# Softmax denominators and final scaling in the second block's attention, with small tidying of a semaphore and a memset

A Trainium2 kernel in raw Bass, reviewed for correctness before it was run.

## The reference

~~~python
import math
import jax, jax.numpy as jnp
from jax import lax
import numpy as np
D_MODEL = 1024
BATCH = 1
SEQ = 1024
DEPTH = 1
HEAD_DIM = 64
DIL_GROUPS = ((128, 1), (512, 4), (2048, 16))
N_DIL_GROUPS = 3
A_HEADS_PER_GROUP = 4
A_HEADS = N_DIL_GROUPS * A_HEADS_PER_GROUP
A_WIDTH = A_HEADS * HEAD_DIM
A_OUT = A_HEADS_PER_GROUP * HEAD_DIM
SB_HEADS = 8
SB_WIDTH = SB_HEADS * HEAD_DIM
BLOCK = 128
ROPE_THETA = 10000.0
MEM_LEN = 256
X_HEADS = 4
X_HEAD_DIM = 128
X_WIDTH = X_HEADS * X_HEAD_DIM
D_FF = ((8 * D_MODEL // 3 + 127) // 128) * 128
CONV_WIDTH = 3
EPS = 1e-6
IN_COLS = 3 * A_WIDTH + 3 * SB_WIDTH + 2 * D_MODEL
def rms_norm(x, g):
    xf = x.astype(jnp.float32)
    y = xf * lax.rsqrt(jnp.mean(xf * xf, axis=-1, keepdims=True) + EPS)
    return (y * g.astype(jnp.float32)).astype(x.dtype)
def rope(x, pos):
    dh = x.shape[-1]
    half = dh // 2
    inv_freq = 1.0 / (ROPE_THETA ** (jnp.arange(half, dtype=jnp.float32) * (2.0 / dh)))
    ang = pos.astype(jnp.float32)[:, None] * inv_freq[None, :]
    cos = jnp.cos(ang)[None, :, None, :]
    sin = jnp.sin(ang)[None, :, None, :]
    xf = x.astype(jnp.float32)
    x1, x2 = xf[..., :half], xf[..., half:]
    out = jnp.concatenate([x1 * cos - x2 * sin, x2 * cos + x1 * sin], axis=-1)
    return out.astype(x.dtype)
def local_window_attn(q, k, v, n_back):
    n, L, dh = q.shape
    nb = -(-L // BLOCK)
    lp = nb * BLOCK
    pad = lp - L
    qp = jnp.pad(q.astype(jnp.float32), ((0, 0), (0, pad), (0, 0)))
    kp = jnp.pad(k.astype(jnp.float32), ((0, 0), (BLOCK, pad), (0, 0)))
    vp = jnp.pad(v.astype(jnp.float32), ((0, 0), (BLOCK, pad), (0, 0)))
    qb = qp.reshape(n, nb, BLOCK, dh)
    kb = jnp.concatenate([kp[:, :lp].reshape(n, nb, BLOCK, dh),
                          kp[:, BLOCK:].reshape(n, nb, BLOCK, dh)], axis=2)
    vb = jnp.concatenate([vp[:, :lp].reshape(n, nb, BLOCK, dh),
                          vp[:, BLOCK:].reshape(n, nb, BLOCK, dh)], axis=2)
    s = jnp.einsum('nbqd,nbkd->nbqk', qb, kb) * (dh ** -0.5)
    a_idx = jnp.arange(BLOCK)[:, None]
    c_idx = jnp.arange(2 * BLOCK)[None, :]
    dist = a_idx - c_idx + BLOCK
    kpos = jnp.arange(nb)[:, None, None] * BLOCK + c_idx[None] - BLOCK
    mask = ((dist >= 0) & (dist <= n_back))[None] & (kpos >= 0)
    s = jnp.where(mask[None], s, -jnp.inf)
    lse = jax.nn.logsumexp(s, axis=-1)
    p = jnp.exp(s - lse[..., None])
    o = jnp.einsum('nbqk,nbkd->nbqd', p, vb)
    return o.reshape(n, lp, dh)[:, :L], lse.reshape(n, lp)[:, :L]
def dilated_group(q, k, v, dilation, n_back):
    b, s, h, dh = q.shape
    L = s // dilation
    def split(t):
        return t.reshape(b, L, dilation, h, dh).transpose(0, 3, 2, 1, 4).reshape(b * h * dilation, L, dh)
    o, lse = local_window_attn(split(q), split(k), split(v), n_back)
    o = o.reshape(b, h, dilation, L, dh).transpose(0, 3, 2, 1, 4).reshape(b, s, h, dh)
    lse = lse.reshape(b, h, dilation, L).transpose(0, 3, 2, 1).reshape(b, s, h)
    return o, lse
def dilated_mixture(q, k, v):
    b, s = q.shape[0], q.shape[1]
    outs, lses = [], []
    for g, (window, dilation) in enumerate(DIL_GROUPS):
        sl = slice(g * A_HEADS_PER_GROUP, (g + 1) * A_HEADS_PER_GROUP)
        o, l = dilated_group(q[:, :, sl], k[:, :, sl], v[:, :, sl], dilation, window // dilation)
        outs.append(o)
        lses.append(l)
    o = jnp.stack(outs, axis=0)
    wts = jax.nn.softmax(jnp.stack(lses, axis=0), axis=0)
    y = jnp.sum(wts[..., None] * o, axis=0)
    return y.reshape(b, s, A_OUT)
def stick_breaking(q, k, v):
    b, s, h, dh = q.shape
    nb = s // BLOCK
    qf = q.astype(jnp.float32) * (dh ** -0.5)
    kf = k.astype(jnp.float32)
    vf = v.astype(jnp.float32)
    qb = qf.reshape(b, nb, BLOCK, h, dh).transpose(1, 0, 3, 2, 4)
    kpos = jnp.arange(s)
    def block(args):
        qblk, t0 = args
        z = jnp.einsum('bhqd,bshd->bhqs', qblk, kf)
        tq = t0 + jnp.arange(BLOCK)
        mask = kpos[None, :] < tq[:, None]
        log_keep = jnp.where(mask, jax.nn.log_sigmoid(-z), 0.0)
        after = lax.cumsum(log_keep, axis=3, reverse=True) - log_keep
        a = jnp.where(mask, jnp.exp(jax.nn.log_sigmoid(z) + after), 0.0)
        return jnp.einsum('bhqs,bshd->bhqd', a, vf)
    o = lax.map(block, (qb, jnp.arange(nb) * BLOCK))
    return o.transpose(1, 0, 3, 2, 4).reshape(b, s, h * dh)
def memory_cross_attn(n, m, w_xq, w_xkv, w_xo):
    b, s, _ = n.shape
    ml = m.shape[1]
    q = (n @ w_xq).reshape(b, s, X_HEADS, X_HEAD_DIM)
    kv = m @ w_xkv
    k = kv[..., :X_WIDTH].reshape(b, ml, X_HEADS, X_HEAD_DIM)
    v = kv[..., X_WIDTH:].reshape(b, ml, X_HEADS, X_HEAD_DIM)
    sc = jnp.einsum('bshd,bmhd->bhsm', q.astype(jnp.float32), k.astype(jnp.float32)) * (X_HEAD_DIM ** -0.5)
    p = jax.nn.softmax(sc, axis=-1)
    o = jnp.einsum('bhsm,bmhd->bshd', p, v.astype(jnp.float32)).reshape(b, s, X_WIDTH)
    return o.astype(n.dtype) @ w_xo
def conv_gated_mlp(n, w_up, conv_w, conv_b, w_down):
    u = n @ w_up
    c = u.shape[-1]
    u = lax.conv_general_dilated(
        u, conv_w.astype(u.dtype)[:, None, :], window_strides=(1,),
        padding=[(CONV_WIDTH - 1, 0)], dimension_numbers=('NWC', 'WIO', 'NWC'),
        feature_group_count=c) + conv_b.astype(u.dtype)
    gate, val = u[..., :D_FF], u[..., D_FF:]
    return (jax.nn.silu(gate) * val) @ w_down
def first_inputs(seed: int = 0) -> dict:
    key = jax.random.key(seed)
    ks = jax.random.split(key, 20)
    f32 = jnp.float32
    def w(k, shape, fan_in):
        return jax.random.normal(k, shape, f32) * (fan_in ** -0.5)
    def gain(k, shape):
        return 1.0 + 0.02 * jax.random.normal(k, shape, f32)
    L = DEPTH
    return {
        "x": jax.random.normal(ks[0], (BATCH, SEQ, D_MODEL), f32),
        "mem": jax.random.normal(ks[1], (BATCH, MEM_LEN, D_MODEL), f32),
        "ln_mix_g": gain(ks[2], (L, D_MODEL)),
        "w_in": w(ks[3], (L, D_MODEL, IN_COLS), D_MODEL),
        "b_gate": 0.02 * jax.random.normal(ks[4], (L, 2 * D_MODEL), f32),
        "w_branch_a": w(ks[5], (L, A_OUT, D_MODEL), A_OUT),
        "w_branch_b": w(ks[6], (L, SB_WIDTH, D_MODEL), SB_WIDTH),
        "w_out": w(ks[7], (L, D_MODEL, D_MODEL), D_MODEL),
        "ln_x_g": gain(ks[8], (L, D_MODEL)),
        "ln_mem_g": gain(ks[9], (L, D_MODEL)),
        "w_xq": w(ks[10], (L, D_MODEL, X_WIDTH), D_MODEL),
        "w_xkv": w(ks[11], (L, D_MODEL, 2 * X_WIDTH), D_MODEL),
        "w_xo": w(ks[12], (L, X_WIDTH, D_MODEL), X_WIDTH),
        "ln_ffn_g": gain(ks[13], (L, D_MODEL)),
        "w_up": w(ks[14], (L, D_MODEL, 2 * D_FF), D_MODEL),
        "conv_w": w(ks[15], (L, CONV_WIDTH, 2 * D_FF), CONV_WIDTH),
        "conv_b": 0.02 * jax.random.normal(ks[16], (L, 2 * D_FF), f32),
        "w_down": w(ks[17], (L, D_FF, D_MODEL), D_FF),
        "ln_f_g": gain(ks[18], (D_MODEL,)),
    }
def first_block(x, mem, ln_mix_g, w_in, b_gate, w_branch_a, w_branch_b, w_out,
              ln_x_g, ln_mem_g, w_xq, w_xkv, w_xo,
              ln_ffn_g, w_up, conv_w, conv_b, w_down, ln_f_g):
    b, s, _ = x.shape
    pos = jnp.arange(s)
    splits = [A_WIDTH, 2 * A_WIDTH, 3 * A_WIDTH,
              3 * A_WIDTH + SB_WIDTH, 3 * A_WIDTH + 2 * SB_WIDTH, 3 * A_WIDTH + 3 * SB_WIDTH,
              3 * A_WIDTH + 3 * SB_WIDTH + D_MODEL]
    h = x
    for l in range(DEPTH):
        n = rms_norm(h, ln_mix_g[l])
        proj = n @ w_in[l]
        qa, ka, va, qb, kb, vb, ga, gb = jnp.split(proj, splits, axis=-1)
        qa = rope(qa.reshape(b, s, A_HEADS, HEAD_DIM), pos)
        ka = rope(ka.reshape(b, s, A_HEADS, HEAD_DIM), pos)
        va = va.reshape(b, s, A_HEADS, HEAD_DIM)
        ya = dilated_mixture(qa, ka, va).astype(h.dtype) @ w_branch_a[l]
        yb = stick_breaking(qb.reshape(b, s, SB_HEADS, HEAD_DIM),
                            kb.reshape(b, s, SB_HEADS, HEAD_DIM),
                            vb.reshape(b, s, SB_HEADS, HEAD_DIM)).astype(h.dtype) @ w_branch_b[l]
        gate_a = jax.nn.sigmoid(ga + b_gate[l, :D_MODEL])
        gate_b = jax.nn.sigmoid(gb + b_gate[l, D_MODEL:])
        h = h + (gate_a * ya + gate_b * yb) @ w_out[l]
        n = rms_norm(h, ln_x_g[l])
        m = rms_norm(mem, ln_mem_g[l])
        h = h + memory_cross_attn(n, m, w_xq[l], w_xkv[l], w_xo[l])
        n = rms_norm(h, ln_ffn_g[l])
        h = h + conv_gated_mlp(n, w_up[l], conv_w[l], conv_b[l], w_down[l])
    return rms_norm(h, ln_f_g)
CHUNK = 64
N_META = 16
Q_BLOCK = 128
NEG_INF = -1e30
ROPE_BASE = 10000.0
FOX_HEADS = 8
FOX_HEAD_DIM = D_MODEL // (2 * FOX_HEADS)
FOX_WIDTH = FOX_HEADS * FOX_HEAD_DIM
MLA_HEADS = 8
MLA_NOPE_DIM = 64
MLA_ROPE_DIM = 32
MLA_V_DIM = D_MODEL // (2 * MLA_HEADS)
MLA_Q_RANK = D_MODEL // 4
MLA_KV_RANK = D_MODEL // 8
MLA_QK_DIM = MLA_NOPE_DIM + MLA_ROPE_DIM
MLA_WIDTH = MLA_HEADS * MLA_V_DIM
D_MIX = FOX_WIDTH + MLA_WIDTH
IN_SPLITS = (FOX_WIDTH, FOX_WIDTH, FOX_WIDTH, FOX_HEADS, FOX_WIDTH,
             MLA_Q_RANK, MLA_KV_RANK, MLA_ROPE_DIM, MLA_WIDTH)
D_IN = sum(IN_SPLITS)
def _rmsnorm(x, g):
    xf = x.astype(jnp.float32)
    r = lax.rsqrt(jnp.mean(xf * xf, axis=-1, keepdims=True) + EPS)
    return (xf * r * g.astype(jnp.float32)).astype(x.dtype)
def _rope(x, cos, sin):
    half = x.shape[-1] // 2
    x1, x2 = x[..., :half], x[..., half:]
    c, s = cos[None, :, None, :], sin[None, :, None, :]
    return jnp.concatenate([x1 * c - x2 * s, x1 * s + x2 * c], axis=-1)
def _chunk_id(p):
    return jnp.where(p < N_META, 0, 1 + (p - N_META) // CHUNK)
def _chunk_end(p):
    if p < N_META:
        return N_META
    return N_META + ((p - N_META) // CHUNK + 1) * CHUNK
def _block_sweep(q, k, v, scale, key_end, mask_and_bias):
    L = q.shape[1]
    outs = []
    for q0 in range(0, L, Q_BLOCK):
        kend = key_end(q0)
        s = jnp.einsum('bqhd,bkhd->bhqk', q[:, q0:q0 + Q_BLOCK], k[:, :kend]).astype(jnp.float32) * scale
        s = mask_and_bias(s, q0, kend)
        p = jax.nn.softmax(s, axis=-1).astype(v.dtype)
        outs.append(jnp.einsum('bhqk,bkhd->bqhd', p, v[:, :kend]))
    return jnp.concatenate(outs, axis=1)
def _layer(x, norm_pre, norm_post, w_in, b_f, q_norm, w_uq, kv_norm, w_ukv, w_out, cos, sin):
    B, L, _ = x.shape
    h = _rmsnorm(x, norm_pre)
    proj = h @ w_in
    (fq, fk, fv, f_logit, f_gate, c_q, c_kv, k_r, m_gate) = jnp.split(
        proj, np.cumsum(IN_SPLITS)[:-1].tolist(), axis=-1)
    fq = fq.reshape(B, L, FOX_HEADS, FOX_HEAD_DIM)
    fk = fk.reshape(B, L, FOX_HEADS, FOX_HEAD_DIM)
    fv = fv.reshape(B, L, FOX_HEADS, FOX_HEAD_DIM)
    log_f = jax.nn.log_sigmoid((f_logit + b_f).astype(jnp.float32))
    cum = jnp.cumsum(log_f, axis=1).transpose(0, 2, 1)
    def fox_mask_bias(s, q0, kend):
        qpos = q0 + jnp.arange(Q_BLOCK)
        kpos = jnp.arange(kend)
        decay = cum[:, :, q0:q0 + Q_BLOCK, None] - cum[:, :, None, :kend]
        return jnp.where(kpos[None, :] <= qpos[:, None], s + decay, NEG_INF)
    fox = _block_sweep(fq, fk, fv, FOX_HEAD_DIM ** -0.5,
                       lambda q0: q0 + Q_BLOCK, fox_mask_bias)
    fox = fox.reshape(B, L, FOX_WIDTH) * jax.nn.silu(f_gate)
    q = (_rmsnorm(c_q, q_norm) @ w_uq).reshape(B, L, MLA_HEADS, MLA_QK_DIM)
    q = jnp.concatenate([q[..., :MLA_NOPE_DIM], _rope(q[..., MLA_NOPE_DIM:], cos, sin)], axis=-1)
    kv = (_rmsnorm(c_kv, kv_norm) @ w_ukv).reshape(B, L, MLA_HEADS, MLA_NOPE_DIM + MLA_V_DIM)
    k_nope, mv = kv[..., :MLA_NOPE_DIM], kv[..., MLA_NOPE_DIM:]
    k_rope = _rope(k_r[:, :, None, :], cos, sin)
    k = jnp.concatenate([k_nope, jnp.broadcast_to(k_rope, (B, L, MLA_HEADS, MLA_ROPE_DIM))], axis=-1)
    def mla_mask(s, q0, kend):
        cq = _chunk_id(q0 + jnp.arange(Q_BLOCK))
        ck = _chunk_id(jnp.arange(kend))
        return jnp.where(ck[None, :] <= cq[:, None], s, NEG_INF)
    mla = _block_sweep(q, k, mv, MLA_QK_DIM ** -0.5,
                       lambda q0: min(L, _chunk_end(q0 + Q_BLOCK - 1)), mla_mask)
    mla = mla.reshape(B, L, MLA_WIDTH) * jax.nn.silu(m_gate)
    y = jnp.concatenate([fox, mla], axis=-1) @ w_out
    return x + _rmsnorm(y, norm_post)
def second_inputs(seed: int = 0) -> dict:
    key = jax.random.key(seed)
    ks = jax.random.split(key, 14)
    n = jax.random.normal
    f32 = jnp.float32
    return {
        "x": n(ks[0], (BATCH, SEQ, D_MODEL), f32),
        "meta": n(ks[1], (N_META, D_MODEL), f32),
        "norm_pre": 1.0 + 0.05 * n(ks[2], (DEPTH, D_MODEL), f32),
        "norm_post": 1.0 + 0.05 * n(ks[3], (DEPTH, D_MODEL), f32),
        "w_in": n(ks[4], (DEPTH, D_MODEL, D_IN), f32) * D_MODEL ** -0.5,
        "b_f": 2.0 + 0.5 * n(ks[5], (DEPTH, FOX_HEADS), f32),
        "q_norm": 1.0 + 0.05 * n(ks[6], (DEPTH, MLA_Q_RANK), f32),
        "w_uq": n(ks[7], (DEPTH, MLA_Q_RANK, MLA_HEADS * MLA_QK_DIM), f32) * MLA_Q_RANK ** -0.5,
        "kv_norm": 1.0 + 0.05 * n(ks[8], (DEPTH, MLA_KV_RANK), f32),
        "w_ukv": n(ks[9], (DEPTH, MLA_KV_RANK, MLA_HEADS * (MLA_NOPE_DIM + MLA_V_DIM)), f32) * MLA_KV_RANK ** -0.5,
        "w_out": n(ks[10], (DEPTH, D_MIX, D_MODEL), f32) * D_MIX ** -0.5,
    }
def second_block(x, meta, norm_pre, norm_post, w_in, b_f, q_norm, w_uq, kv_norm, w_ukv, w_out):
    B, S, D = x.shape
    L = S + N_META
    Lp = ((L + Q_BLOCK - 1) // Q_BLOCK) * Q_BLOCK
    h = jnp.concatenate([
        jnp.broadcast_to(meta.astype(x.dtype)[None], (B, N_META, D)),
        x,
        jnp.zeros((B, Lp - L, D), x.dtype)], axis=1)
    pos = jnp.arange(Lp, dtype=jnp.float32)
    inv_freq = ROPE_BASE ** (-jnp.arange(0, MLA_ROPE_DIM, 2, dtype=jnp.float32) / MLA_ROPE_DIM)
    ang = pos[:, None] * inv_freq[None, :]
    cos, sin = jnp.cos(ang).astype(x.dtype), jnp.sin(ang).astype(x.dtype)
    for l in range(DEPTH):
        h = _layer(h, norm_pre[l], norm_post[l], w_in[l], b_f[l], q_norm[l], w_uq[l],
                   kv_norm[l], w_ukv[l], w_out[l], cos, sin)
    return h[:, N_META:N_META + S]
def setup_inputs(seed=0):
    out = dict(first_inputs(seed))
    for name, value in second_inputs(seed + 1).items():
        if name != "x":
            out[name + "_2"] = value
    return out
def reference(
    x, mem, ln_mix_g, w_in, b_gate, w_branch_a, w_branch_b, w_out, ln_x_g, ln_mem_g, w_xq,
    w_xkv, w_xo, ln_ffn_g, w_up, conv_w, conv_b, w_down, ln_f_g, meta_2, norm_pre_2,
    norm_post_2, w_in_2, b_f_2, q_norm_2, w_uq_2, kv_norm_2, w_ukv_2, w_out_2,
):
    x = first_block(
        x, mem, ln_mix_g, w_in, b_gate, w_branch_a, w_branch_b, w_out, ln_x_g, ln_mem_g, w_xq,
        w_xkv, w_xo, ln_ffn_g, w_up, conv_w, conv_b, w_down, ln_f_g,
    )
    return second_block(
        x, meta_2, norm_pre_2, norm_post_2, w_in_2, b_f_2, q_norm_2, w_uq_2, kv_norm_2, w_ukv_2,
        w_out_2,
    )
_drawn_inputs = setup_inputs
def setup_inputs(seed=0):
    import zlib
    import numpy as np
    out = dict(_drawn_inputs(seed))
    spreads = {}
    factors = {'ln_mix_g': 3.94,
     'b_gate': 8.0,
     'ln_x_g': 8.0,
     'ln_mem_g': 8.0,
     'q_norm_2': 6.078,
     'kv_norm_2': 3.896,
     'ln_ffn_g': 5.76,
     'conv_b': 6.079}
    for name, (base, spread) in spreads.items():
        noise = np.random.default_rng([zlib.crc32(name.encode()), seed]).standard_normal(out[name].shape)
        drawn = base * np.exp(spread * noise) if base else spread * noise
        out[name] = __import__('jax').numpy.asarray(drawn.astype(out[name].dtype))
    for name, factor in factors.items():
        out[name] = (out[name] * factor).astype(out[name].dtype)
    return out
~~~

## The kernel before

This version passed the check below.

Parts that the change does not touch are left out, as marked.

~~~python
from contextlib import ExitStack
import concourse.bass as bass
from concourse import mybir
F32 = mybir.dt.float32
F32R = mybir.dt.float32r
BF16 = mybir.dt.bfloat16
ACT = mybir.ActivationFunctionType
ALU = mybir.AluOpType
AX_X = mybir.AxisListType.X
P = 128
D = 1024
C = D // P
T = 1024
NT = T // P
HALF = 512
MEM = 256
META = 16
HD = 64
A_GROUPS = 3
A_DIL = (1, 4, 16)
A_WIDTH = 768
SB_WIDTH = 512
X_WIDTH = 512
D_FF = 2816
FOX_WIDTH = 512
KV_CHUNKS = 4
EPS = 1e-6
NEG = -1e30
MW = 192
QA, KA, VA = 0, A_WIDTH, 2 * A_WIDTH
QB, KB, VB = 3 * A_WIDTH, 3 * A_WIDTH + SB_WIDTH, 3 * A_WIDTH + 2 * SB_WIDTH
GA = 3 * A_WIDTH + 3 * SB_WIDTH
GB = GA + D
FQ, FK, FV, FLOG, FGATE = 0, 512, 1024, 1536, 1544
CQ, CKV, KR, MGATE = 2056, 2312, 2440, 2472
# ... lines 36 to 74 left out
NUP = 2 * D_FF // P
V_BGATE = 7 * C
V_CONVW = V_BGATE + 2 * C
V_CONVB = V_CONVW + 3 * 2 * D_FF // P
V_QN = V_CONVB + 2 * D_FF // P
V_KVN = V_QN + 2
V_BF = V_KVN + 1
V_END = V_BF + 1
# ... lines 83 to 111 left out
A_LAST = (3, 3, 1)
# ... lines 113 to 160 left out
def program(nc, a, out):
# ... lines 162 to 165 left out
    A_JOBS = list("wwwwxwwwxwwx") + ["o"] * 6
    A_UNITS = 10 + 10 + 2 + 20
# ... lines 168 to 174 left out
    X_JOBS = list("wwoooo") + list("xxxw") * 2
# ... lines 176 to 196 left out
    NTILES = last.w0 + last.iters * last.tiles
    scratch_c = nc.dram_tensor("decay_rows", (2, 8, T + META), F32, kind="Internal").ap()
    scratch_h = nc.dram_tensor("residual_spill", (P, C * T), F32, kind="Internal").ap()
    with ExitStack() as ctx:
        def sem(name):
            return ctx.enter_context(nc.semaphore(name))
        def sb(name, shape, dt=F32, where=ctx):
            return where.enter_context(nc.sbuf_tensor(name, shape, dt))
        hT = sb("hT", [P, C, T])
        NH = sb("NH", [P, C, T + META], F32R)
        NL = sb("NL", [P, C, T + META], F32R)
        w_raw = [sb(f"w_raw{s}", [P, 1024]) for s in range(2)]
        WH = [sb(f"w_high{s}", [P, 1024], F32R) for s in range(2)]
        WL = [sb(f"w_low{s}", [P, 1024], F32R) for s in range(2)]
# ... lines 211 to 232 left out
        with ExitStack() as s:
# ... lines 234 to 236 left out
            MH = sb("mem_high", [P, C, MEM], F32R, s)
            ML = sb("mem_low", [P, C, MEM], F32R, s)
# ... lines 239 to 264 left out
        with ExitStack() as s:
            YH = sb("y_high", [P, 6, T], F32R, s)
            YL = sb("y_low", [P, 6, T], F32R, s)
# ... lines 268 to 285 left out
                cg = [sb(f"conv_gate{n}", [P, T], F32, s2) for n in range(2)]
                cv = [sb(f"conv_val{n}", [P, T], F32, s2) for n in range(2)]
                aH = sb("act_high", [P, 2, T], F32R, s2)
                aL = sb("act_low", [P, 2, T], F32R, s2)
        first.close()
        with ExitStack() as s:
            oT = sb("oT", [P, 8, T], F32, s)
            with ExitStack() as s2:
                lz, lx, lcs, one_row = (sb(n, [8, T + META], F32, s2) for n in ("lz", "lx", "lcs", "one_row"))
                cH = sb("decay_high", [8, T + META], F32R, s2)
                cL = sb("decay_low", [8, T + META], F32R, s2)
            with ExitStack() as s2:
                yF = sb("yF", [P, C, T], F32, s2)
            m3 = [sb(f"max_parts{h}", [P, NT, 3], F32, s) for h in range(2)]
            mN = [sb(f"minus_max{h}", [P, NT], F32, s) for h in range(2)]
            mtH = [sb(f"maxT_high{h}", [NT, P], F32R, s) for h in range(2)]
            mtL = [sb(f"maxT_low{h}", [NT, P], F32R, s) for h in range(2)]
            vtm = sb("vtm", [P, META], F32, s)
            uF = vtF = sb("uF", [P, T], F32, s)
            dF = sb("dF", [P, T], F32, s)
            with ExitStack() as s2:
                pF = sb("pF", [P, 2, HALF], F32, s2)
                vF = sb("vF", [P, NT + 1, MW], F32, s2)
                qF = sb("qF", [P, T], F32, s2)
                kF = sb("kF", [P, T + META], F32, s2)
                kx = [sb(f"key_rows{h}", [HD + 1, T + META], F32R, s2) for h in range(2)]
                sel_k = sb("sel_k", [HD + 1, P], F32R, s2)
            with ExitStack() as s2:
                pM = sb("pM", [P, 2, HALF], F32, s2)
                vM = sb("vM", [P, NT + 1, MW], F32, s2)
                qM = [sb(f"qM{h}", [P, T], F32, s2) for h in range(2)]
                kM = [sb(f"kM{h}", [96, T + META], F32, s2) for h in range(2)]
                rope_m = sb("rope_m", [P, T + META], F32, s2)
            with ExitStack() as s2:
                lat = sb("latents", [P, 3, T + META], F32, s2)
        ps = ctx.enter_context(nc.psum_tensor("ps", [P, 8, HALF], F32))
        pair = [ps[:, 2 * n:2 * n + 2, :].rearrange("p a b -> p (a b)") for n in range(2)]
        bank = [ps[:, 4 + n, :] for n in range(4)]
        c_landed = sem("c_landed")
        c_ready = sem("c_ready")
        x_landed = [sem(f"x_landed{n}") for n in range(4)]
        w_landed = [sem(f"w_landed{n}") for n in range(2)]
        w_high = sem("w_high_ready")
        w_ready = sem("w_ready")
        tile_done = sem("tile_done")
        job_done = sem("job_done")
        job_free = [sem(f"job_free{n}") for n in range(2)]
        unit_done = sem("unit_done")
        unit_free = [sem(f"unit_free{n}") for n in range(4)]
        n_sq, sq_used, n_std, n_rs, n_tmp, n_hi, n_lo = (
            sem(x) for x in ("n_square", "n_square_used", "n_std", "n_rstd", "n_scaled", "n_high", "n_low"))
        spilled = sem("residual_spilled")
        a_q, a_row, a_pv, a_dve, a_y = (
            sem(x) for x in ("a_qk_ready", "a_shift_ready", "a_prob_used", "a_dve_step", "a_y_ready"))
        y_high, y_low, reloaded, g_t, g_h, g_m = (
            sem(x) for x in ("y_high_ready", "y_low_ready", "residual_reloaded", "mix_ready", "mix_high_ready",
                             "mix_low_ready"))
        w_part = sem("w_part_landed")
        x_neg, x_turned, x_pv, x_o, x_oh, x_ol = (
            sem(x) for x in ("x_minus_max_ready", "x_maxT_ready", "x_prob_used", "x_out_ready", "x_out_high_ready", "x_out_low_ready"))
        x_rows = [sem(f"x_rows_landed{h}") for h in range(2)]
        f_c, f_c1, f_act, f_prod, f_hi, f_lo = (
            sem(x) for x in ("conv_started", "conv_tap1", "silu_done", "act_ready", "act_high_ready",
                             "act_low_ready"))
        l_dve, l_act, l_cs, l_hl, l_spill = (
            sem(x) for x in ("decay_dve_step", "decay_act_step", "decay_scanned", "decay_split", "decay_spilled"))
        k_set, kx_in = sem("second_block_set"), [sem(f"key_rows_landed{h}") for h in range(2)]
        p_neg, p_turned, p_pv, p_den, p_u, p_dve, p_o, p_v = (
            sem(x) for x in ("p_minus_max_ready", "p_maxT_ready", "p_prob_used", "p_denominator_ready",
                             "p_numerator_ready", "p_dve_step", "p_out_ready", "p_v_ready"))
        p_rows = [sem(f"p_rows_landed{h}") for h in range(2)]
        rope2_in, q_nope, k_nope, r_dve, q_rot = (
            sem(x) for x in ("rope2_landed", "q_nope_ready", "k_nope_ready", "rope_dve_step", "q_rope_ready"))
        o_high, o_low, y_out, n_add = sem("o_high_ready"), sem("o_low_ready"), sem("y_ready"), sem("n_added")
        out_ready, out_stored = sem("out_ready"), [sem(f"out_stored{n}") for n in range(2)]
        a_rows = [sem(f"a_row_landed{n}") for n in range(2)]
        rope_in = sem("rope_tables_landed")
        s_abs, s_e, s_l, s_sp, s_tri, s_acc, s_pv, s_zero = (
            sem(x) for x in ("sb_minus_abs", "sb_exp", "sb_log", "sb_softplus_ready", "sb_sums_done",
                             "sb_carry_ready", "sb_weights_used", "sb_carry_zeroed"))
        masks_cast = sem("masks_cast")
        def wait_done(eng, st, i, k):
            w, v = st.done(i, k)
            eng.wait_ge(tile_done if w else job_done, v)
        def wait_pair(eng, st, i, k):
            eng.wait_ge(job_free[st.slot(k)], st.jobs_before(i, k))
        def wait_freed(eng, st, i, k):
            eng.wait_ge(job_free[st.slot(k)], st.jobs_before(i, k) + 1)
        def wait_unit_freed(eng, st, i, u):
            eng.wait_ge(unit_free[st.bank(u)], st.units_before(i, u) + 1)
        def wait_bank(eng, st, i, u):
            eng.wait_ge(unit_free[st.bank(u)], st.units_before(i, u))
        def wait_unit(eng, st, i, u):
            eng.wait_ge(unit_done, st.unit(i, u) + 1)
        hv = hT[:, :, :]
        gain = lambda n: vecs[:, n * C:(n + 1) * C]
        oc = lambda n: oT[:, n, :]
        ud = [uF[:, :], dF[:, :]]
        NORMS = {
            "mem": (st_nmem, memT[:, :, :], MEM, gain(2), D, (MH[:, :, :], ML[:, :, :]), sq, nrm),
            "mix": (st_nmix, hv, T, gain(0), D, (NH[:, :, 0:T], NL[:, :, 0:T]), sq, nrm),
            "x": (st_nx, hv, T, gain(1), D, (NH[:, :, 0:T], NL[:, :, 0:T]), sq1, nrm1),
            "ffn": (st_nf, hv, T, gain(3), D, (NH[:, :, 0:T], NL[:, :, 0:T]), sq1, nrm1),
            "fin": (st_nfin, hv, T, gain(4), D, "keep", sq1, nrm1),
            "pre": (st_npre, hv, T, gain(5), D, (NH[:, :, 0:T], NL[:, :, 0:T]), [oc(0), oc(1)], [oc(2), oc(3)]),
            "prem": (st_nprem, metaT[:, :, :], META, gain(5), D,
                     (NH[:, :, T:T + META], NL[:, :, T:T + META]), [oc(0), oc(1)], [oc(2), oc(3)]),
            "q": (st_nq, lat[:, 0:2, 0:T], T, vecs[:, V_QN:V_QN + 2], 256,
                  (NH[:, 0:2, 0:T], NL[:, 0:2, 0:T]), ud, ud),
            "kv": (st_nkv, lat[:, 2:3, 0:T], T, vecs[:, V_KVN:V_KVN + 1], 128,
                   (NH[:, 2:3, 0:T], NL[:, 2:3, 0:T]), ud, ud),
            "kvm": (st_nkvm, lat[:, 2:3, T:T + META], META, vecs[:, V_KVN:V_KVN + 1], 128,
                    (NH[:, 2:3, T:T + META], NL[:, 2:3, T:T + META]), ud, ud),
            "post": (st_npost, yF[:, :, :], T, gain(6), D, "add", [oc(0), oc(1)], [oc(2), oc(3)]),
        }
        UPDATED = {"x": (st_g1, 0, 0), "ffn": (st_x[1], 0, 6), "fin": (st_f1, 0, 0)}
        NORM = {}
        n_calls = n_chunks = n_split = 0
        for name, norm in NORMS.items():
            NORM[name] = (n_calls, n_chunks, n_split)
            n_calls, n_chunks = n_calls + 1, n_chunks + norm[1].shape[1]
            if not isinstance(norm[5], str):
                n_split += norm[1].shape[1]
        def norm_act(act, name):
            st, src, width, _, d, dst, sq_, nrm_ = NORMS[name]
            call, base, split = NORM[name]
            cs, nt, rows = src.shape[1], max(width // P, 1), min(width, P)
            if base:
                act.wait_ge(sq_used, base)
            if sq_ is nrm_:
                act.wait_ge(n_lo, split)
            for c in range(cs):
                if c >= 2:
                    act.wait_ge(sq_used, base + c - 1)
                if name == "pre":
                    act.wait_ge(n_tmp, NORM["fin"][1] + c + 1)
                if name in UPDATED:
                    u_st, u_i, u_k = UPDATED[name]
                    wait_freed(act, u_st, u_i, u_k + c)
                nc.scalar.activation(sq_[c % 2][:, 0:width], src[:, c, :], ACT.Square).then_inc(n_sq, 1)
            act.wait_ge(sq_used, base + cs)
            if call:
                act.wait_ge(n_rs, call)
            nc.scalar.activation(std[0:rows, 0:nt], pair[st.slot(0)][0:rows, 0:2 * nt:2], ACT.Sqrt,
                                 scale=1.0 / d, bias=eps[0:rows, :]).then_inc(n_std, 1)
            act.wait_ge(n_std, call + 1)
            nc.scalar.sem_inc(job_free[st.slot(0)], 1)
# ... lines 433 to 455 left out
        def norm_dve(dve, name):
# ... lines 457 to 459 left out
            wait_freed(dve, st, 0, 0)
            nc.vector.reciprocal(rstd[0:rows, 0:nt], std[0:rows, 0:nt]).then_inc(n_rs, 1)
            wait_done(dve, st, 0, 1)
            R = pair[st.slot(1)][:, 0:width]
# ... lines 464 to 467 left out
            def add(c):
                dve.wait_ge(n_tmp, base + c + 1)
                nc.vector.tensor_tensor(hT[:, c, :], hT[:, c, :], nrm_[c % 2][:, 0:width], ALU.add).then_inc(n_add, 1)
            if split:
                dve.wait_ge(n_lo, split)
            for c in range(cs):
                if not isinstance(dst, str) and c >= 2:
                    dve.wait_ge(n_lo, split + c - 1)
                if dst == "add" and c >= 2:
                    dve.wait_ge(n_add, c - 1)
                to = src[:, c, :] if dst == "keep" else nrm_[c % 2][:, 0:width]
                nc.vector.scalar_tensor_tensor(to, src[:, c, :], g_[:, c:c + 1], R, ALU.mult, ALU.mult)\
# ... lines 480 to 490 left out
        def dense(pe, st, i, k, w, xh, xl, kc=C, width=T, ready=None, at=0, step=P, meta=None, parts=None):
            slot = (st.w0 + w) % 2
            pe.wait_ge(w_ready, st.tile(i, w) + 1)
# ... lines 494 to 521 left out
        def load_parts(sp, st, i, w, before, parts):
            slot = (st.w0 + w) % 2
            sp.wait_ge(w_ready, st.tile(i, w) - 1)
# ... lines 525 to 533 left out
        def load_tile(sp, st, i, w, *parts):
            slot = (st.w0 + w) % 2
            if not (isinstance(i, int) and st.tile(i, w) < 2):
                sp.wait_ge(w_ready, st.tile(i, w) - 1)
# ... lines 538 to 545 left out
        XS, NM, KV, NX, SB = st_load, st_nmem, st_kv, st_nmix, st_sb
        SBU = sb_units()
# ... lines 548 to 553 left out
        PO, XO = pair_order(), x_order()
# ... lines 555 to 559 left out
        def _(sp):
# ... lines 561 to 580 left out
            for p in range(2):
                A = st_a[p]
# ... lines 583 to 690 left out
        def _(act):
# ... lines 692 to 717 left out
            for p in range(2):
                A = st_a[p]
# ... lines 720 to 746 left out
            with act.Fori(0, SB.iters) as i:
                for q in range(2):
                    J, U = 5 * q, 24 * q
# ... lines 750 to 813 left out
            for p in range(2):
                X = st_x[p]
# ... lines 816 to 882 left out
            def attend_act(st, i, q, pb, p_t, scale, k_u):
                U = 58 * q
# ... lines 885 to 954 left out
            for c in range(C):
                if c == C - 1:
                    act.wait_ge(p_o, 9)
                nc.scalar.activation(NH[:, c, 0:T], oT[:, c, :], ACT.Copy).then_inc(o_high, 1)
            act.wait_ge(o_low, C)
            with act.Fori(0, OUT.iters) as i:
                for x in range(2):
# ... lines 962 to 976 left out
        def _(dve):
# ... lines 978 to 1063 left out
            for p in range(2):
                A = st_a[p]
# ... lines 1066 to 1074 left out
                for what in seq:
# ... lines 1076 to 1084 left out
                    elif what[0] == "pv" and what[3] == A_LAST[what[2]]:
                        dve.wait_ge(a_pv, 20 * p + what[4] + 1)
                        gather(A, 12 + 3 * what[1] + what[2], what[1], what[2])
                link(nc.vector.reciprocal(acc_d[:, :], acc_d[:, :]))
                dve.wait_ge(spilled, 16)
                link(nc.vector.tensor_tensor(yT[:, p, :], acc_u[:, :], acc_d[:, :], ALU.mult))
# ... lines 1091 to 1102 left out
            with dve.Fori(0, SB.iters) as i:
                for q in range(2):
                    J, U = 5 * q, 24 * q
# ... lines 1106 to 1161 left out
            for p in range(2):
                X = st_x[p]
                def output(h):
                    ku = 2 + 2 * h
                    dve.wait_ge(x_pv, 8 * p + 4 * h + 4)
                    if 2 * p + h:
                        dve.wait_ge(x_o, 2 * p + h)
                        dve.wait_ge(x_ol, 2 * p + h)
                    nc.vector.reciprocal(dX[:, :], pair[X.slot(ku + 1)]).then_inc(job_free[X.slot(ku + 1)], 1)
                    wait_freed(dve, X, 0, ku + 1)
                    nc.vector.tensor_tensor(uX[:, :], pair[X.slot(ku)], dX[:, :], ALU.mult).then_inc(x_o, 1)
# ... lines 1173 to 1200 left out
            norm_dve(dve, "ffn")
            def taps(st, i, job, n, x, v):
                k = job(2 * x + v)
                ft = x + v * (D_FF // P)
                c_, src = (cv if v else cg)[x], pair[st.slot(k)]
                dve.wait_ge(f_c, n * 4 + (2 * x + v + 1))
                w1 = vecs[:, bass.ds(n * 2 + (V_CONVW + NUP + ft), 1)]
                w0 = vecs[:, bass.ds(n * 2 + (V_CONVW + ft), 1)]
                nc.vector.scalar_tensor_tensor(c_[:, 1:T], src[:, 0:T - 1], w1, c_[:, 1:T], ALU.mult, ALU.add)\
                    .then_inc(f_c1, 1)
                dve.wait_ge(f_c1, n * 4 + (2 * x + v + 1))
                nc.vector.scalar_tensor_tensor(c_[:, 2:T], src[:, 0:T - 2], w0, c_[:, 2:T], ALU.mult, ALU.add)\
                    .then_inc(job_free[st.slot(k)], 1)
            def products(st, i, job, n):
                def product(x):
                    dve.wait_ge(f_act, n * 2 + (x + 1))
                    wait_freed(dve, st, i, job(2 * x + 1))
                    nc.vector.tensor_tensor(cv[x][:, :], cv[x][:, :], cg[x][:, :], ALU.mult).then_inc(f_prod, 1)
                def low(x):
                    dve.wait_ge(f_hi, n * 2 + (x + 1))
                    dve.wait_ge(f_prod, n * 2 + (x + 1))
                    nc.vector.tensor_tensor(aL[:, x, :], cv[x][:, :], aH[:, x, :].bitcast(F32), ALU.subtract)\
                        .then_inc(f_lo, 1)
                taps(st, i, job, n, 0, 1)
                product(0)
                taps(st, i, job, n, 1, 0)
                low(0)
                taps(st, i, job, n, 1, 1)
                product(1)
                low(1)
            taps(F0, 0, lambda k: k, 0, 0, 0)
            products(F0, 0, lambda k: k, 0)
            with dve.Fori(0, FFN.iters) as i:
                taps(FFN, i, f_job, i + 1, 0, 0)
                add_update(dve, FFN, i, 1)
                products(FFN, i, f_job, i + 1)
            add_update(dve, F1, 0, 0)
            for k in range(6, 8):
                wait_freed(dve, F1, 0, k)
            norm_dve(dve, "fin")
            dve.wait_ge(n_tmp, NORM["fin"][1] + C)
            norm_dve(dve, "pre")
            norm_dve(dve, "prem")
            LG = st_log
            nc.vector.memset(one_row[:, :], 1.0).then_inc(l_dve, 1)
            for src, dst in ((bank[LG.bank(0)][0:8, 0:META], lz[:, 0:META]), (pair[LG.slot(0)][0:8, :], lz[:, META:])):
                if src.shape[1] == META:
                    wait_unit(dve, LG, 0, 0)
                else:
                    wait_done(dve, LG, 0, 0)
                r = nc.vector.tensor_scalar(dst, src, vecs[0:8, V_BF:V_BF + 1], -1.0, ALU.add, ALU.mult)
                r.then_inc(unit_free[LG.bank(0)] if src.shape[1] == META else job_free[LG.slot(0)], 1)
            wait_freed(dve, LG, 0, 0)
            nc.vector.sem_inc(l_dve, 1)
            nc.vector.scalar_tensor_tensor(lx[:, :], lz[:, :], -1.0, lz[:, :], ALU.mult, ALU.min).then_inc(l_dve, 1)
            dve.wait_ge(l_act, 2)
            nc.vector.scalar_tensor_tensor(lz[:, :], lz[:, :], 0.0, lx[:, :], ALU.max, ALU.add).then_inc(l_cs, 1)
            dve.wait_ge(l_cs, 1)
            nc.vector.tensor_tensor_scan(lcs[:, :], one_row[:, :], lz[:, :], 0.0, ALU.mult, ALU.add).then_inc(l_cs, 1)
            dve.wait_ge(l_cs, 2)
            for dst, src in ((slice(0, T), slice(META, META + T)), (slice(T, T + META), slice(0, META))):
                r = nc.vector.tensor_copy(cH[:, dst], lcs[:, src])
            r.then_inc(l_hl, 1)
            dve.wait_ge(l_hl, 1)
            for dst, src in ((slice(0, T), slice(META, META + T)), (slice(T, T + META), slice(0, META))):
                r = nc.vector.tensor_tensor(cL[:, dst], lcs[:, src], cH[:, dst].bitcast(F32), ALU.subtract)
            r.then_inc(l_hl, 1)
            dve.wait_ge(l_spill, 32)
            for t_ in (sel_k, kx[0], kx[1]):
                r = nc.vector.memset(t_[:, :].bitcast(F32), 0.0)
            for h in range(2):
                r = nc.vector.memset(m3[h][:, :, :], NEG)
                r = nc.vector.memset(shift[h][0:3, :].bitcast(F32), 1.0)
            for v_ in (vF,):
                r = nc.vector.memset(v_[:, :, HD:P], 1.0)
            r.then_inc(l_dve, 1)
            dve.wait_ge(l_dve, 4)
            nc.vector.memset(sel_k[0:3, :].bitcast(F32), 1.0)
            for h in range(2):
                nc.vector.memset(kx[h][0:1, :].bitcast(F32), 1.0)
                r = nc.vector.memset(kx[h][HD:HD + 1, :].bitcast(F32), 1.0)
            r.then_inc(l_dve, 1)
            dve.wait_ge(l_dve, 5)
            nc.vector.memset(sel_k[0:1, :].bitcast(F32), 0.0).then_inc(k_set, 1)
            def attend_dve(st, i, q, pb, v_t, out_chunk):
                U = 58 * q
                def denominators(h, k_u):
                    dve.wait_ge(p_pv, pb * 28 + (14 * (h + 1) + 2))
                    dve.wait_ge(p_o, pb + 1)
                    nc.vector.reciprocal(dF[HD * h:HD * h + HD, :],
                                          pair[st.slot(k_u + h)][HD * (1 - h):HD * (1 - h) + HD, :]).then_inc(p_den, 1)
                k_u = out_chunk[1]
                for what in PO:
                    if what[0] == "vtm":
                        b = st.bank(U + 1)
                        wait_unit(dve, st, i, U + 1)
                        nc.vector.tensor_copy(v_t[0:META, NT, :].rearrange("p (s d) -> p s d", s=3)[:, 0:3:2, :],
                                              bank[b][0:META, 0:P].rearrange("p (s d) -> p s d", s=2))\
                            .then_inc(unit_free[b], 1)
                    elif what[0] in ("p1", "p1m"):
                        h, unit = what[1], what[-1]
                        b = st.bank(U + unit)
                        wait_unit(dve, st, i, U + unit)
                        if what[0] == "p1m":
                            r = nc.vector.tensor_reduce(m3[h][:, :, 2:3].rearrange("p a b -> p (a b)"),
                                                        bank[b][:, 0:P].rearrange("p (n c) -> p n c", n=NT), AX_X, ALU.max)
                        else:
                            t, c = what[2], what[3]
                            n = min(HALF, (t + 1) * P - c * HALF)
                            r = nc.vector.tensor_reduce(m3[h][:, t, c:c + 1], bank[b][:, 0:n], AX_X, ALU.max)
                        r.then_inc(unit_free[b], 1)
                        if unit == p1_last[h]:
                            wait_unit_freed(dve, st, i, U + unit)
                            nc.vector.tensor_reduce(mN[h][:, :], m3[h][:, :, :], AX_X, ALU.max, negate=True)\
                                .then_inc(p_neg, 1)
                    elif what[0] == "mt":
                        _, h, unit = what
                        b = st.bank(U + unit)
                        src = bank[b][0:NT, 0:P]
                        wait_unit(dve, st, i, U + unit)
                        nc.vector.tensor_copy(mtH[h][:, :], src).then_inc(p_turned, 1)
                        dve.wait_ge(p_turned, pb * 2 + (h + 1))
                        nc.vector.tensor_tensor(mtL[h][:, :], src, mtH[h][:, :].bitcast(F32), ALU.subtract)\
                            .then_inc(unit_free[b], 1)
                denominators(0, k_u)
                denominators(1, k_u)
                dve.wait_ge(p_den, pb * 2 + 2)
                dve.wait_ge(p_u, pb * 2 + 2)
                nc.vector.tensor_tensor(uF[:, :], uF[:, :], dF[:, :], ALU.mult).then_inc(p_dve, 1)
                dve.wait_ge(p_dve, pb + 1)
                o_ = oT[:, bass.ds(out_chunk[0], 1), :].rearrange("p a b -> p (a b)")
                nc.vector.tensor_tensor(o_, o_, uF[:, :], ALU.mult).then_inc(p_o, 1)
            for x in range(2):
                wait_freed(dve, GT, GT.iters - 1, x)
            with dve.Fori(0, FOX.iters) as i:
                for q in range(2):
                    J, pb, U = 6 * q, i * 2 + q, 58 * q
                    wait_done(dve, FOX, i, J + 1)
                    nc.vector.tensor_copy(kF[:, 0:T], pair[FOX.slot(J + 1)]).then_inc(job_free[FOX.slot(J + 1)], 1)
                    b = FOX.bank(U)
                    wait_unit(dve, FOX, i, U)
                    nc.vector.tensor_copy(kF[:, T:T + META], bank[b][:, 0:META])
                    nc.vector.tensor_copy(vtm[:, :], bank[b][:, META:2 * META]).then_inc(unit_free[b], 1)
                    wait_done(dve, FOX, i, J + 3)
                    nc.vector.tensor_copy(vF[:, 0:NT, :].rearrange("p t (s d) -> p t s d", s=3)[:, :, 0:3:2, :],
                                          pair[FOX.slot(J + 3)].rearrange("p (t s d) -> p t s d", s=2, d=HD))\
                        .then_inc(job_free[FOX.slot(J + 3)], 1)
                    attend_dve(FOX, i, q, pb, vF, (i * 2 + q, J + 4))
            dve.wait_ge(p_o, 5)
            dve.wait_ge(rope2_in, 16)
            R0, R1, R2 = HD, 96, P
            for src, wait_, lo, n in ((bank[LAT.bank(0)], wait_unit, T, META), (pair[LAT.slot(0)], wait_done, 0, T)):
                wait_(dve, LAT, 0, 0)
                nc.vector.tensor_tensor(uF[R0:R1, 0:n], src[R0:R1, 0:n], rope_m[R0:R1, lo:lo + n], ALU.mult)
                nc.vector.tensor_tensor(dF[R0:R1, 0:n], src[R1:R2, 0:n], rope_m[R1:R2, lo:lo + n], ALU.mult)\
                    .then_inc(unit_free[LAT.bank(0)] if n == META else job_free[LAT.slot(0)], 1)
                if n == META:
                    wait_unit_freed(dve, LAT, 0, 0)
                else:
                    wait_freed(dve, LAT, 0, 0)
                for h in range(2):
                    r = nc.vector.tensor_tensor(kM[h][R0:R1, lo:lo + n], uF[R0:R1, 0:n], dF[R0:R1, 0:n], ALU.add)
                if n == META:
                    r.then_inc(l_dve, 1)
                    dve.wait_ge(l_dve, 6)
            r.then_inc(q_rot, 1)
            for name in ("q", "kv", "kvm"):
                norm_dve(dve, name)
            dve.wait_ge(n_lo, NORM["kvm"][2] + 1)
            nc.vector.memset(vM[:, :, HD:P], 1.0).then_inc(k_set, 1)
            rt1, rt2 = dF, pM[:, :, :].rearrange("p a b -> p (a b)")
            with dve.Fori(0, MLA.iters) as i:
                for q in range(2):
                    J, pm, U = 7 * q, i * 2 + q, 58 * q
                    pb = i * 2 + (q + 4)
                    for h in range(2):
                        k, n = J + 2 * h, pm * 2 + h
                        wait_done(dve, MLA, i, k)
                        dve.wait_ge(p_o, pb + 1)
                        dve.wait_ge(q_rot, n + 1)
                        src = pair[MLA.slot(k)]
                        nc.vector.tensor_tensor(rt1[R0:R1, :], src[R0:R1, :], rope_m[R0:R1, 0:T], ALU.mult)
                        nc.vector.tensor_tensor(rt2[R0:R1, :], src[R1:R2, :], rope_m[R1:R2, 0:T], ALU.mult)\
                            .then_inc(r_dve, 1)
                        dve.wait_ge(r_dve, n + 1)
                        nc.vector.tensor_tensor(qM[h][R0:R1, :], rt1[R0:R1, :], rt2[R0:R1, :], ALU.add)\
                            .then_inc(q_rot, 1)
                        dve.wait_ge(q_rot, n + 2)
                        dve.wait_ge(q_nope, n + 1)
                        nc.vector.sem_inc(job_free[MLA.slot(k)], 1)
                        wait_done(dve, MLA, i, k + 1)
                        nc.vector.tensor_copy(kM[h][0:HD, 0:T], pair[MLA.slot(k + 1)][0:HD, :]).then_inc(k_nope, 1)
                    b = MLA.bank(U)
                    wait_unit(dve, MLA, i, U)
                    for h in range(2):
                        nc.vector.tensor_copy(kM[h][0:HD, T:T + META], bank[b][0:HD, h * META:(h + 1) * META])
                        r = nc.vector.tensor_copy(vtm[HD * h:HD * h + HD, :], bank[b][HD:P, h * META:(h + 1) * META])
                    r.then_inc(unit_free[b], 1)
                    wait_done(dve, MLA, i, J + 4)
                    nc.vector.tensor_copy(vM[:, 0:NT, :].rearrange("p t (s d) -> p t s d", s=3)[:, :, 0:3:2, :],
                                          pair[MLA.slot(J + 4)].rearrange("p (t s d) -> p t s d", s=2, d=HD))\
                        .then_inc(job_free[MLA.slot(J + 4)], 1)
                    attend_dve(MLA, i, q, pb, vM, (i * 2 + (q + 4), J + 5))
            for c in range(C):
                dve.wait_ge(o_high, c + 1)
                if c == 0:
                    dve.wait_ge(p_o, 9)
                nc.vector.tensor_tensor(NL[:, c, 0:T], oT[:, c, :], NH[:, c, 0:T].bitcast(F32), ALU.subtract)\
                    .then_inc(o_low, 1)
            norm_dve(dve, "post")
        @block.tensor
        def _(pe):
# ... lines 1413 to 1423 left out
            with pe.Fori(0, KV.iters) as i:
                dense(pe, KV, i, 0, 0, MH, ML, width=MEM, ready=NORM["mem"][2])
                pe.wait_ge(w_ready, KV.tile(i, 1) + 1)
# ... lines 1427 to 1437 left out
            for p in range(2):
                A = st_a[p]
# ... lines 1440 to 1450 left out
                for what in a_order():
# ... lines 1452 to 1501 left out
                    elif what[0] == "pv":
# ... lines 1503 to 1512 left out
                        for x in range(per):
                            t = per * u + x
                            v_ = vA[g][:, t, 0:P] if h == 0 else vA[g][:, t, HD:MW]
                            own = pA[m % 3][:, x * P:(x + 1) * P] if g == 2 else pA[m % 3][:, x * 256:x * 256 + P]
                            mm = nc.tensor.matmul(y[:, t * P:(t + 1) * P], v_, own,
                                                  start=(g == 2 or t % lt == 0), stop=True, skip_group_check=True)
                            if g < 2 and t % lt != lt - 1:
                                mm = nc.tensor.matmul(y[:, (t + 1) * P:(t + 2) * P], v_,
                                                      pA[m % 3][:, x * 256 + P:x * 256 + 256],
                                                      start=True, stop=False, skip_group_check=True)
                        mm.then_inc(a_pv, 1)
            with pe.Fori(0, SB.iters) as i:
                for q in range(2):
                    J, U = 5 * q, 24 * q
# ... lines 1527 to 1600 left out
            for p in range(2):
                X = st_x[p]
# ... lines 1603 to 1660 left out
            def attend_pe(st, i, q, pb, keys, queries, v_t, p_t, side, m_q, m_k, k_v, k_u, ready):
                U = 58 * q
                for what in PO:
# ... lines 1664 to 1713 left out
                    elif what[0] == "pv":
# ... lines 1715 to 1722 left out
                        vc = slice(0, P) if h == 0 else slice(HD, MW)
                        v_ = v_t[0:META, NT, vc] if j < 0 else v_t[:, j, vc]
                        p_ = p_t[0:META, n % 2, :] if j < 0 else p_t[:, n % 2, c0:HALF]
                        nc.tensor.matmul(pair[st.slot(k_u + h)][:, half * HALF + c0:(half + 1) * HALF], v_, p_,
                                         start=(j < 0), stop=(j == 3 + 4 * half)).then_inc(p_pv, 1)
            def turn(st, i, k):
# ... lines 1729 to 1732 left out
            with pe.Fori(0, FOX.iters) as i:
                for q in range(2):
# ... lines 1735 to 1746 left out
                    attend_pe(FOX, i, q, pb, lambda h: kF[HD * h:HD * h + HD, :], lambda h: qF[HD * h:HD * h + HD, :],
                              vF, pF, (sel_k[:, :], lambda h: kx[h]), m_own, m_ownT, J + 3, J + 4, ready)
            for x in range(4):
                if x < 2:
# ... lines 1751 to 1756 left out
            with pe.Fori(0, MLA.iters) as i:
                for q in range(2):
                    J, U = 7 * q, 58 * q
# ... lines 1760 to 1774 left out
            with pe.Fori(0, OUT.iters) as i:
                for x in range(2):
                    dense(pe, OUT, i, x, x, NH, NL, ready=0, parts=o_low)
            norm_pe(pe, "post")
            pe.wait_ge(n_add, C)
            for t in range(NT):
                wait_pair(pe, st_st, 0, t)
# ... lines 1782 to 1784 left out
_INS = ["x", "mem", "ln_mix_g", "w_in", "b_gate", "w_branch_a", "w_branch_b", "w_out", "ln_x_g", "ln_mem_g", "w_xq",
# ... lines 1786 to 1821 left out
def kernel(**inputs):
# ... lines 1823 to 1827 left out
    for name, value in [(n, inputs[n]) for n in _INS] + [("vecs", vectors(inputs))] + sorted(constants().items()):
        value = np.ascontiguousarray(value)
        arrays[f"in_{name}"] = value
        views[name] = nc.dram_tensor(f"in_{name}", value.shape, mybir.dt.from_np(value.dtype),
                                     kind="ExternalInput").ap()
    out = nc.dram_tensor("out", (T, D), F32, kind="ExternalOutput").ap()
# ... lines 1834 to 1837 left out
~~~

## The change

Each head pair of the second block's attention should stop running two half-height reciprocals straight out of PSUM. The two denominator halves are copied into the matching halves of `dF`. A single 128-partition reciprocal then runs in place in SBUF before the numerators are scaled. `p_dve` now counts two steps per pair, the semaphore `y_out` is dropped, and a one-element loop around the `vF` memset is flattened.

~~~diff
--- before.py
+++ after.py
@@ -355,9 +355,9 @@
                              "p_numerator_ready", "p_dve_step", "p_out_ready", "p_v_ready"))
         p_rows = [sem(f"p_rows_landed{h}") for h in range(2)]
         rope2_in, q_nope, k_nope, r_dve, q_rot = (
             sem(x) for x in ("rope2_landed", "q_nope_ready", "k_nope_ready", "rope_dve_step", "q_rope_ready"))
-        o_high, o_low, y_out, n_add = sem("o_high_ready"), sem("o_low_ready"), sem("y_ready"), sem("n_added")
+        o_high, o_low, n_add = sem("o_high_ready"), sem("o_low_ready"), sem("n_added")
         out_ready, out_stored = sem("out_ready"), [sem(f"out_stored{n}") for n in range(2)]
         a_rows = [sem(f"a_row_landed{n}") for n in range(2)]
         rope_in = sem("rope_tables_landed")
         s_abs, s_e, s_l, s_sp, s_tri, s_acc, s_pv, s_zero = (
@@ -1270,10 +1270,9 @@
                 r = nc.vector.memset(t_[:, :].bitcast(F32), 0.0)
             for h in range(2):
                 r = nc.vector.memset(m3[h][:, :, :], NEG)
                 r = nc.vector.memset(shift[h][0:3, :].bitcast(F32), 1.0)
-            for v_ in (vF,):
-                r = nc.vector.memset(v_[:, :, HD:P], 1.0)
+            r = nc.vector.memset(vF[:, :, HD:P], 1.0)
             r.then_inc(l_dve, 1)
             dve.wait_ge(l_dve, 4)
             nc.vector.memset(sel_k[0:3, :].bitcast(F32), 1.0)
             for h in range(2):
@@ -1286,9 +1285,9 @@
                 U = 58 * q
                 def denominators(h, k_u):
                     dve.wait_ge(p_pv, pb * 28 + (14 * (h + 1) + 2))
                     dve.wait_ge(p_o, pb + 1)
-                    nc.vector.reciprocal(dF[HD * h:HD * h + HD, :],
+                    nc.vector.tensor_copy(dF[HD * h:HD * h + HD, :],
                                           pair[st.slot(k_u + h)][HD * (1 - h):HD * (1 - h) + HD, :]).then_inc(p_den, 1)
                 k_u = out_chunk[1]
                 for what in PO:
                     if what[0] == "vtm":
@@ -1324,11 +1323,13 @@
                             .then_inc(unit_free[b], 1)
                 denominators(0, k_u)
                 denominators(1, k_u)
                 dve.wait_ge(p_den, pb * 2 + 2)
+                nc.vector.reciprocal(dF[:, :], dF[:, :]).then_inc(p_dve, 1)
+                dve.wait_ge(p_dve, pb * 2 + 1)
                 dve.wait_ge(p_u, pb * 2 + 2)
                 nc.vector.tensor_tensor(uF[:, :], uF[:, :], dF[:, :], ALU.mult).then_inc(p_dve, 1)
-                dve.wait_ge(p_dve, pb + 1)
+                dve.wait_ge(p_dve, pb * 2 + 2)
                 o_ = oT[:, bass.ds(out_chunk[0], 1), :].rearrange("p a b -> p (a b)")
                 nc.vector.tensor_tensor(o_, o_, uF[:, :], ALU.mult).then_inc(p_o, 1)
             for x in range(2):
                 wait_freed(dve, GT, GT.iters - 1, x)
~~~

## The check

The check is the build for the chip, then a run in the instruction-level simulator with its race detector on. The run must end, and the outputs must be finite and agree with the reference within bounds. The ways it can end:

A. it passes
B. a data race: two accesses to the same memory (SBUF, PSUM or DRAM) that nothing orders, a PSUM bank conflict among them
C. a semaphore race: a wait that different increments can meet, or an increment or clear that is not ordered with a wait and can change what the wait sees
D. deadlock or hang: instructions wait on each other for ever, whether the build finds the cycle, the simulator stops, or the run times out
E. NaN or inf turns up in an output or on the way
F. wrong values: finite, but they differ from the reference by more than the check allows
G. a read of memory that was never written or still holds another tile's data, or an access out of bounds
H. the build refuses the kernel: no space, an operand or instruction that the hardware rules do not allow, or a check of the builder such as low-precision accumulation
I. the chip stops the program with an error

## The review, before the run

**`p_dve` counts.** This is the main risk, because the semaphore now rises twice per pair. The reciprocal increments it and `dve.wait_ge(p_dve, pb * 2 + 1)` follows. The product increments it and `dve.wait_ge(p_dve, pb * 2 + 2)` follows.
- FOX has `pb` 0 to 3, so the waits run 1, 2 up to 7, 8.
- MLA has `pb = i * 2 + (q + 4)`, so it starts at 9 on a count of exactly 8 and ends at 16.
- The old wait, `pb + 1`, shows that `attend_dve` was the only incrementer. Every increment is awaited on the same engine before the next is issued, so no wait can be met by the wrong one.

A consumer on another engine with an old-scale value would now pass early, and some of the ACT and PE code is not shown. The visible protocol makes that unlikely. `uF` stays live until `o_ * uF`, which signals `p_o`, so a writer of `uF`/`vtF` needs `p_o` and not `p_dve`. The visible reuse points use `p_o`: `dve.wait_ge(p_o, pb + 1)`, `dve.wait_ge(p_o, 5)` and the final `p_o, 9`.

**`dF`.**
- Each copy writes its own 64 partitions and increments `p_den`, so all 128 are written.
- `dve.wait_ge(p_den, pb * 2 + 2)` precedes the in-place reciprocal, so that read sees both halves.
- `p_dve, pb * 2 + 1` orders the reciprocal before the product.
- The next pair's copy overwrites `dF` only after the product was awaited through `p_dve`, and after `p_o, pb + 1`.
- In MLA `rt1` is `dF`. Its rope writes come after `p_o, pb + 1`, and its readers are awaited by `q_rot, n + 2` before the denominators land.

**`uF`.** `dve.wait_ge(p_u, pb * 2 + 2)` still precedes the product. It now sits after the reciprocal, which does not touch `uF`. The in-place multiply is awaited before `o_` reads it.

**PSUM.** The copy reads the same rows of the same pair, after the same `p_pv` wait, as the old reciprocal. It signals `p_den` at the same point, so any release of the job that rests on `p_den` still means that DVE has finished with the bank. DVE reads `HD * (1 - h)` and the numerators lie at `HD * h`, in other quadrants. The Trainium skill's PSUM page says that engines collide per bank and 32-partition quadrant, so this relation is unchanged. The reciprocal no longer touches PSUM.

**Deadlock.** `p_den` is signalled before anything new is awaited. The one added wait is met by the DVE instruction just before it. No cycle is added.

**Layout.** For `h = 0` the stationary columns `0:P` put values on rows 0–63 and ones on 64–127. For `h = 1`, `HD:MW` swaps them. The copy moves rows 64–127 to 0–63 and rows 0–63 to 64–127, which matches the numerators. The file already has a DVE copy across a 64-partition offset, `vtm[HD * h:...]` from `bank[b][HD:P, ...]`. It also has an in-place reciprocal, on `acc_d`.

**Numerics.** An fp32 copy followed by an fp32 reciprocal gives what the direct reciprocal gave. The input and output patterns of the in-place operation are identical, so there is no partial overlap. The Trainium skill's VectorE page warns only about partial overlap.

**Vector hazards.** The new instructions have one tensor input each. The product's two SBUF inputs both start at partition 0.

**Tidying.** `vF[:, :, HD:P]` gets the same memset, and `r.then_inc(l_dve, 1)` still attaches to it, so the wait for 4 is unchanged. `y_out` appears in no shown code beyond its definition. A hidden use would raise a name error at build.

**Least trusted.** The doubled meaning of `p_dve` for code that is not shown deserves the least trust, then the removal of `y_out`. The `p_o` guards on the shared buffers close the first as far as the text allows. The second looks like the removal of an unused name.

Chances: A 91%, B 3%, C 1%, D 1%, E 0.5%, F 1%, G 0.5%, H 1.5%, I 0.5%.

Forecast: A

## The result

The version passed the check.

## Which parts matter

Each of these was run through the same check:

- the change without its part at lines 359 to 359 (from `o_high, o_low, y_out, n_add = sem("o_high_ready"), sem("o_low_ready"),`) of the kernel before: passed the check
- the change without its part at lines 1274 to 1275 (from `for v_ in (vF,):`) of the kernel before: passed the check
- the change without its part at lines 1328 to 1330 (from `dve.wait_ge(p_u, pb * 2 + 2)`) of the kernel before: gave wrong values ("output 0 (1, 1024, 1024): relative error 6.177e-01 (under 2e-2 is asked for); farthest at (0, 532, 907): 4.49082088470459 for -1.3409087657928467")

## Why

The change takes one step apart. `denominators` used to write the inverse of each denominator half straight into `dF`. It now copies the half, and one `nc.vector.reciprocal(dF[:, :], dF[:, :])` inverts all 128 partitions in SBUF. The two halves of the edit depend on each other.

The run without the part at lines 1328 to 1330 shows one direction of this. It kept the copies and the old wait, but had no reciprocal. The numerators were then multiplied by the denominators instead of by their inverses, and the check reported a relative error of 6.177e-01 where under 2e-2 is asked for. The values stay finite, which fits this: the denominators are finite sums of exponentials, and the "post" norm rescales each row afterwards. The synchronisation of that run was consistent, with one `p_dve` increment per pair and `pb + 1` waited for. The numbers were the reported fault.

**`dF` is complete before it is inverted.** For `h = 0` the copy reads PSUM rows 64–127 into `dF` rows 0–63, and for `h = 1` rows 0–63 into rows 64–127. Each copy increments `p_den`, and `dve.wait_ge(p_den, pb * 2 + 2)` comes before the reciprocal, so both halves have landed. Waiting for only `pb * 2 + 1` would leave the second half unordered with the in-place read (not run).

**`dF` is inverted before it is used.** The reciprocal carries `.then_inc(p_dve, 1)`, and `dve.wait_ge(p_dve, pb * 2 + 1)` stands before the product. All of this is on one engine, but the Trainium skill's VectorE page says that the drain between Vector instructions does not make a same-engine read after a write safe. The wait is therefore needed.

**The counts.** `p_dve` rises twice per pair, and each rise is awaited before the next is issued. FOX covers `pb` 0 to 3 and ends at 8. MLA starts at `pb` 4, where the first wait is for 9, and ends with `pb` 7 at 16. Each wait is one above what the previous one reached.

The easy slip would be to keep `pb + 1` for the second wait. At `pb` 0 the reciprocal alone would meet it. At `pb` 3 the count already stands at 6 when the pair starts, so a wait for 4 would order nothing. The multiply into `oT` could then read `uF` before the product had landed (not run).

**Reuse.** The next pair's copy into `dF` follows the product, which was awaited, and `dve.wait_ge(p_o, pb + 1)`. In MLA the rope code uses `dF` as `rt1`. It writes after `p_o, pb + 1`, and its last reader is awaited by `dve.wait_ge(q_rot, n + 2)`.

**PSUM.** The copy has the same source rows, the same `p_pv` wait and the same `p_den` increment as the old reciprocal. A release of the bank that rests on `p_den` keeps its meaning, and the added reciprocal touches only SBUF.

**The tidying.** The versions without the `y_out` part and without the `vF` part both passed, so neither edit decides the result.

The runs do not show which of the new waits is indispensable, because no run removed a wait alone. How the left-out code of the other engines uses `p_den` and `p_u` is known only through the pass.

## On a chip

The pass shows that the order and the values hold in the simulator. It does not show whether one full-height reciprocal in SBUF plus two copies from PSUM is faster on a chip than the two old reciprocals. Nothing shown times either form, and no run on a chip is shown.

## The review in hindsight

The forecast was right. Two steps decided it. The first was the count of `p_dve` over both loops: "it starts at 9 on a count of exactly 8 and ends at 16". The second was the tracing of `dF` from both copies through `dve.wait_ge(p_den, pb * 2 + 2)` to the in-place reciprocal.

The numerics step, that a copy followed by a reciprocal "gives what the direct reciprocal gave", agrees with the pass, within the bounds of the check. The run with the copy kept and the reciprocal left out shows only that the reciprocal is needed: the values came out wrong.

The review put its least trust in hidden uses of `p_dve` and `y_out`. The pass found no fault from either, and the version that kept `y_out` passed as well.

## What to carry to other kernels

When one operation is split into a copy and a later in-place step, check that both halves are present and that the in-place step waits for every partial write. Here the version with only the copies gave finite but wrong values. When a semaphore gains a second increment per trip, rework every wait on it with real numbers across all loops that share it. Keep a semaphore wait between a Vector write and a Vector read of the same bytes, since program order alone does not make that read safe.
